# A change to a kernel

A Trainium2 kernel in raw Bass. Each change is traced through the code before it is run; then its result is given, and at the end why.

## The inputs

From the reference program:

~~~python
D_MODEL = 1024
BATCH = 1
SEQ = 1024
DEPTH = 1
MEM_LEN = 256
HEAD_DIM = 64
SWA_HEADS = 8
SWA_KV_HEADS = 2
WINDOW = 128
BLOCK = 128
N_BUCKETS = 32
MAX_DISTANCE = 128
GLA_HEADS = 4
GLA_DK = 32
GLA_DV = 64
GLA_RANK = 16
GLA_TAU = 16.0
GLA_CHUNK = 32
MEM_HEADS = 4
D_FF = 2816
EPS = 1e-6
SWA_Q_W = SWA_HEADS * HEAD_DIM
SWA_KV_W = SWA_KV_HEADS * HEAD_DIM
GLA_QK_W = GLA_HEADS * GLA_DK
GLA_V_W = GLA_HEADS * GLA_DV
MEM_Q_W = MEM_HEADS * HEAD_DIM
MIX_W = SWA_Q_W + GLA_V_W + MEM_Q_W
IN_SIZES = (SWA_Q_W, SWA_KV_W, SWA_KV_W, GLA_QK_W, GLA_QK_W, GLA_V_W, GLA_V_W, GLA_RANK, MEM_Q_W)
IN_W = SWA_Q_W + 2 * SWA_KV_W + 2 * GLA_QK_W + 2 * GLA_V_W + GLA_RANK + MEM_Q_W
kernel_name = "hymba_swa_sink_gla_memxattn_macaron"
_drawn_inputs = setup_inputs
def setup_inputs(seed: int = 0) -> dict:
    key = jax.random.key(seed)
    ks = jax.random.split(key, 24)
    L, D = DEPTH, D_MODEL
    return {
        "x": _normal(ks[0], (BATCH, SEQ, D), 1.0),
        "mem": _normal(ks[1], (BATCH, MEM_LEN, D), 1.0),
        "ffn1_norm": _gain(ks[2], (L, D)),
        "ffn1_w_gate": _normal(ks[3], (L, D, D_FF), D ** -0.5),
        "ffn1_w_up": _normal(ks[4], (L, D, D_FF), D ** -0.5),
        "ffn1_w_down": _normal(ks[5], (L, D_FF, D), D_FF ** -0.5),
        "mix_norm": _gain(ks[6], (L, D)),
        "mem_norm": _gain(ks[7], (L, D)),
        "w_in": _normal(ks[8], (L, D, IN_W), D ** -0.5),
        "w_mem_kv": _normal(ks[9], (L, D, 2 * MEM_Q_W), D ** -0.5),
        "swa_q_norm": _gain(ks[10], (L, HEAD_DIM)),
        "swa_k_norm": _gain(ks[11], (L, HEAD_DIM)),
        "swa_sinks": _normal(ks[12], (L, SWA_HEADS), 0.5),
        "rel_bias": _normal(ks[13], (N_BUCKETS, SWA_HEADS), 0.2),
        "gla_w_gate_up": _normal(ks[14], (L, GLA_RANK, GLA_QK_W), GLA_RANK ** -0.5),
        "gla_b_gate": _normal(ks[15], (L, GLA_QK_W), 0.01),
        "gla_out_norm": _gain(ks[16], (L, GLA_DV)),
        "mem_q_norm": _gain(ks[17], (L, HEAD_DIM)),
        "mem_k_norm": _gain(ks[18], (L, HEAD_DIM)),
        "w_out": _normal(ks[19], (L, MIX_W, D), MIX_W ** -0.5),
        "ffn2_norm": _gain(ks[20], (L, D)),
        "ffn2_w_gate": _normal(ks[21], (L, D, D_FF), D ** -0.5),
        "ffn2_w_up": _normal(ks[22], (L, D, D_FF), D ** -0.5),
        "ffn2_w_down": _normal(ks[23], (L, D_FF, D), D_FF ** -0.5),
    }
def setup_inputs(seed=0):
    import zlib
    import numpy as np
    out = dict(_drawn_inputs(seed))
    spreads = {}
    factors = {'mem_norm': 8.0,
     'swa_q_norm': 8.0,
     'swa_k_norm': 8.0,
     'swa_sinks': 64.0,
     'rel_bias': 13.095,
     'gla_b_gate': 43.909,
     'gla_out_norm': 11.306,
     'mem_q_norm': 8.0,
     'mem_k_norm': 8.0,
     'ffn2_norm': 3.103}
    for name, (base, spread) in spreads.items():
        noise = np.random.default_rng([zlib.crc32(name.encode()), seed]).standard_normal(out[name].shape)
        drawn = base * np.exp(spread * noise) if base else spread * noise
        out[name] = __import__('jax').numpy.asarray(drawn.astype(out[name].dtype))
    for name, factor in factors.items():
        out[name] = (out[name] * factor).astype(out[name].dtype)
    return out
~~~

## The kernel

This version passes the check below. Parts that the changes do not touch are left out, as marked.

~~~python
from contextlib import ExitStack
import itertools
import numpy as np
import concourse.bass as bass
from concourse import mybir
F32 = mybir.dt.float32
F32R = mybir.dt.float32r
U8 = mybir.dt.uint8
ALU = mybir.AluOpType
ACT = mybir.ActivationFunctionType
AX = mybir.AxisListType
P = 128
# ... lines 13 to 15 left out
HALF = 512
# ... lines 17 to 20 left out
KB = 1024
# ... lines 22 to 41 left out
HEAD_GROUPS = 4 * len(HEAD_PARTS) // 2
DOWN_STEPS = PAIRS * len(DOWN_PRODUCTS)
PROJ = ["v", "gv0", "gv1", "glr", "gk", "gq", "mv0", "mv1", "mk0", "mk1", "k",
        "q0", "q1", "q2", "q3", "mq0", "mq1", "gg0", "gg1"]
def split_product(nc, out, w_hi, w_lo, x_hi, x_lo, first, last, resumed=False):
    nc.tensor.matmul(out, w_hi, x_hi, start=first, stop=False, skip_group_check=resumed)
    nc.tensor.matmul(out, w_hi, x_lo, start=False, stop=False, skip_group_check=resumed)
    return nc.tensor.matmul(out, w_lo, x_hi, start=False, stop=last, skip_group_check=resumed)
def build(nc, x_in, mem_in, w_gate1, w_up1, w_down1, w_proj, w_mem, w_out, w_gate2, w_up2, w_down2, gains_in,
          mem_gain_in, head_gains_in, sinks_in, rel_bias_in, bucket_of_in, gate_up_in, gate_bias_in,
          masks_in, ident_in, head_ones_in, out):
    ctx = ExitStack()
    with ctx:
        sb = lambda name, shape, dt=F32: ctx.enter_context(nc.sbuf_tensor(name, shape, dt))
        sem = lambda name: ctx.enter_context(nc.semaphore(name))
        def phase(*tensors):
            with ExitStack() as stack:
# ... lines 59 to 65 stand in the diff
        head_gains = sb("head_gains", [P, 5])
        sinks = sb("sinks", [P, SWA_HEADS])
        gate_bias = sb("gate_bias", [P, P])
        head_of = sb("head_of", [P, GLA_HEADS])
        diag_of = sb("diag_of", [P, NB, GLA_HEADS])
        gate_up_w = sb("gate_up_w", [GLA_RANK, P])
        masks = sb("masks", [P, SPLITS, HEAD], U8)
        rstd_tok = sb("rstd_tok", [P, KT + 2])
        places = itertools.count()
        def place(at, *tensors):
            skip = [(f"skip{next(places)}", [P, at // 4], F32)] if at else []
            return phase(*skip, *tensors)[len(skip):]
        xT, hT_hi, hT_lo = place(0, ("xT", [P, KT, T], F32), ("hT_hi", [P, KT, T], F32R), ("hT_lo", [P, KT, T], F32R))
        qg, kg = zip(*[place((48 + 32 * i) * KB, (f"qg{i}", [P, SPLITS, P], F32), (f"kg{i}", [P, SPLITS, P], F32))
                       for i in range(2)])
        state_heads = place(55 * KB, ("state_heads", [P, GLA_HEADS, GLA_DV], F32))[0]
        tanh_of = place(87 * KB, ("tanh_of", [P, 2, P], F32))[0]
        kg_first = place(196 * KB, ("kg_first", [P, SPLITS, P], F32))[0]
        glu, rstd = place(196 * KB, ("glu", [P, NHALF, HALF], F32), ("rstd", [P, T], F32))
# ... lines 85 to 87 left out
        x_dram = nc.dram_tensor("x_dram", (D, T), F32, kind="Internal").ap()
        his, los, raws = ({}, {}), ({}, {}), ({}, {})
        for f, order in enumerate((PARTS, PARTS[4::-1] + PARTS[5:])):
            for c, r in enumerate(order):
                his[f][r], los[f][r] = place((32 + 16 * c) * KB, (f"hi{r}_{f}", [P, KK, HALF], F32R),
                                             (f"lo{r}_{f}", [P, KK, HALF], F32R))
                raws[f][r] = place((40 + 16 * c) * KB, (f"raw{r}_{f}", [P, KK, HALF], F32))[0]
            los[f]["B22"] = place(24 * KB, (f"loB22_head{f}", [P, KK, HALF], F32R))[0]
            his[f]["B12"], los[f]["B12"] = his[f][("T4", "T2")[f]], his[f]["T3"]
        raws[1]["T1"] = place(112 * KB, ("rawT1_first", [P, KK, HALF], F32))[0]
        ring8 = place(196 * KB, ("ring8", [P, 2, HALF], F32R))[0]
        ring, w_raw = place(144 * KB, ("ring", [P, RING, 2, HALF], F32R), ("w_raw", [P, 2, 4, HALF], F32))
        ring_raw = place(144 * KB, ("ring_raw", [P, RING, 2, HALF], F32))[0]
        down_raw = place(144 * KB, ("down_raw", [P, DOWN_RING, 2, HALF], F32))[0]
        down_ring = place(144 * KB, ("down_ring", [P, DOWN_RING, 2, HALF], F32R))[0]
        wd = [dict(zip(("11", "21", "22", "12"), place(32 * KB, *[(f"wd{q}", [P, PAIRS, HALF], F32)
                                                                  for q in ("11", "21", "22", "12")]))),
              dict(zip(("22", "21", "11"), place(46 * KB, *[(f"wd{q}_mirrored", [P, PAIRS, HALF], F32)
                                                            for q in ("22", "21", "11")])))]
        wd12_mirrored = (place(32 * KB, ("wd12_low", [P, 7, HALF], F32))[0],
                         place(112 * KB, ("wd12_high", [P, PAIRS - 7, HALF], F32))[0])
        G11, U11, act11 = place(188 * KB, ("G11", [P, HALF], F32), ("U11", [P, HALF], F32), ("act11", [P, HALF], F32))
        (G12, U12, G22, U22, G21, act22, act21, act12, actT1, actT2, actT3, actT4) = place(0, *[
            (n, [P, HALF], F32) for n in ("G12", "U12", "G22", "U22", "G21", "act22", "act21", "act12",
                                          "actT1", "actT2", "actT3", "actT4")])
        squares = {0: place(128 * KB, ("squares0", [P, KT, HALF], F32))[0],
                   1: place(80 * KB, ("squares1", [P, KT, HALF], F32))[0]}
        rel_bias, bucket_of = place(188 * KB, ("rel_bias", [N_BUCKETS + 1, SWA_HEADS], F32),
                                    ("bucket_of", [N_BUCKETS + 1, ROW], F32))
        bias_row = place(194 * KB, ("bias_row", [SWA_HEADS, ROW], F32))[0]
        masks_f, spans_raw = place(120 * KB, ("masks_f", [P, LEVELS, P], F32), ("spans_raw", [P, LEVELS, P], F32))
        memT, memT_hi, memT_lo = place(96 * KB, ("memT", [P, KT, MEM], F32), ("memT_hi", [P, KT, MEM], F32R),
                                       ("memT_lo", [P, KT, MEM], F32R))
        qT, mqT = place(96 * KB, ("qT", [P, 4, T], F32), ("mqT", [P, 2, T], F32))
        kT, mkT, mv, vg, gqk, log_a, ggT = place(
            144 * KB, ("kT", [P, T], F32), ("mkT", [P, 2, MEM], F32), ("mv", [P, 2, 2 * P], F32),
            ("vg", [P, NB, 3 * P], F32), ("gqk", [P, 2, T], F32), ("log_a", [P, NB, P], F32), ("ggT", [P, 2, T], F32))
        p_hi, p_lo = place(120 * KB, ("p_hi", [P, 3, D], F32R), ("p_lo", [P, 3, D], F32R))
        p_raw = place(184 * KB, ("p_raw", [P, 3, D], F32))[0]
        (PT1, spans, Pg1, A_T0, A_T1, decays, edges, k_hat_tok, state, span_end, chunk_decay, row_max, shift, sink_shift,
         sink_exp, row_sum, row_inv) = place(
            120 * KB,
            ("PT1", [P, 2, HALF], F32), ("spans", [P, SPLITS + 1, P], F32), ("Pg1", [P, 4, 2 * P], F32),
            ("A_T0", [P, GLA_HEADS, P], F32), ("A_T1", [P, GLA_HEADS, P], F32),
            ("decays", [P, SPLITS + 2, P], F32), ("edges", [P, 2, 2, P], F32), ("k_hat_tok", [P, P], F32),
            ("state", [P, GLA_DV], F32), ("span_end", [P, NB], F32), ("chunk_decay", [P, NB], F32),
# ... lines 134 to 139 stand in the diff
        ps = ctx.enter_context(nc.psum_tensor("ps", [P, 8, HALF], F32))
        BANK_X, BANK_Y, BANK_BIAS, BANK_WARM, BANK_NORM = (0, 2), (1, 3), 4, 5, 6
        WARM = 10
        DOWN_X, DOWN_Y = 4, 0
        NPROJ = len(PROJ)
        MEM_UNITS = ["mk0", "mk1", "mv0", "mv1"]
        X_UNITS = [n for n in PROJ if n not in MEM_UNITS]
        gains_scaled, masks_ready = sem("gains_scaled"), sem("masks_ready")
        mem_landed, bias_stored, bias_landed = sem("mem_landed"), sem("bias_stored"), sem("bias_landed")
        gains_landed, rel_bias_landed = sem("gains_landed"), sem("rel_bias_landed")
        bias_row_summed, bias_row_ready = sem("bias_row_summed"), sem("bias_row_ready")
        p_landed = [sem(f"p_landed{i}") for i in range(3)]
# ... lines 152 to 162 stand in the diff
            "scored probs_ready inverted scaled turned pt_ready values_done shifted sums_ready").split()]
        (biased, swa_hi_ready, swa_lo_ready, mem_y_hi_ready, mem_y_lo_ready, spans_landed, span_summed, decay_ready, q_gated,
         k_gated, edge_ready, diag_set, level_ready, level_taken, k_hat_turned, k_hat_copied, kv_ready, state_ready,
         state_spread, o_ready, o_copied) = [sem(n) for n in (
            "biased swa_hi_ready swa_lo_ready mem_y_hi_ready mem_y_lo_ready spans_landed span_summed decay_ready q_gated "
            "k_gated edge_ready diag_set level_ready level_taken k_hat_turned k_hat_copied kv_ready state_ready "
            "state_spread o_ready o_copied").split()]
        const_landed = sem("const_landed")
        const_set = sem("const_set")
        x_landed = [sem(f"x_landed{i}") for i in range(8)]
# ... lines 173 to 179 stand in the diff
        squared = sem("squared")
        sumsq_added = sem("sumsq_added")
        norm_summed = sem("norm_summed")
        norm_rooted = sem("norm_rooted")
        rstd_ready = sem("rstd_ready")
        masks_landed, span_built, spans_stored = sem("masks_landed"), sem("span_built"), sem("spans_stored")
        x_squared, x_scaled, x_normed = [sem(n) for n in "x_squared x_scaled x_normed".split()]
        part_added = {n: sem(f"part_added{n}") for n in ("T1", "T2", "T3", "T4")}
        part_hi, part_ready = sem("part_hi"), sem("part_ready")
        w_landed = [{q: sem(f"w_landed{x}_{q}") for q in ("11", "12", "21", "22")} for x in range(2)]
        w_summed, op_hi, op_ready = sem("w_summed"), sem("op_hi"), sem("op_ready")
        wd_summed = {n: sem(f"wd_summed{n}") for n in ("S1", "S2", "S3", "S4")}
        prod_done, copied, added, silued, acted, act_t = [sem(n) for n in "prod_done copied added silued acted act_t".split()]
        act_stored = {r: sem(f"act_stored{r}") for r in PARTS}
        wd_landed = {q: [sem(f"wd_landed{q}_{c}") for c in range(3)] for q in ("11", "12", "21", "22")}
        b_landed = [sem(f"b_landed{i}") for i in range(DOWN_RING // 2)]
        xr_landed = [sem(f"xr_landed{i}") for i in range(4)]
        step_done, tile_done, down_added = sem("step_done"), sem("tile_done"), sem("down_added")
# ... lines 198 to 205 left out
        def wait(eng, s, value):
            if isinstance(value, int) and value <= 0:
                return
            eng.wait_ge(s, value)
# ... lines 210 to 254 left out
        def prep_scale(dve, f, m):
            x_in_place(dve, f, 0, m)
            nc.vector.tensor_scalar(scaled_x(f, m, 0), part(xT, m, 0), gains[:, 2 * f, m:m + 1], None, ALU.mult
# ... lines 258 to 260 left out
        def prep_norm(dve, f, h, m):
# ... lines 262 to 264 left out
            if f == 0 and h == 0 and m < KK:
                dve.wait_ge(x_scaled, m + 1)
                ins = nc.vector.tensor_tensor(at, at, by, ALU.mult)
            else:
                x_in_place(dve, f, h, m)
                ins = nc.vector.scalar_tensor_tensor(out=at, in0=part(xT, m, h), scalar=gains[:, 2 * f, m:m + 1], in1=by,
                                                     op0=ALU.mult, op1=ALU.mult)
            ins.then_inc(x_normed, 1)
        def sum_t1(dve, f, j):
            dve.wait_ge(x_normed, x_normed_count(f, 1, j))
            nc.vector.tensor_tensor(part_raw(f, "T2", j), part_raw(f, "T3", j), part_raw(f, "T1", j), ALU.subtract
                                    ).then_inc(part_added["T1"], 1)
        def sum_t3(dve, f, j):
# ... lines 278 to 280 left out
            nc.vector.tensor_tensor(part_raw(f, "T3", j), part_raw(f, "B22", j), part_raw(f, "T3", j), ALU.subtract
                                    ).then_inc(part_added["T3"], 1)
        def sum_t2(dve, f, j):
# ... lines 284 to 286 left out
            nc.vector.tensor_tensor(part_raw(f, "B22", j), part_raw(f, "B22", j), part_raw(f, "T2", j), ALU.subtract
                                    ).then_inc(part_added["T2"], 1)
        def sum_t4(dve, f, j):
            dve.wait_ge(part_added["T2"], f * KK + j + 1)
            nc.vector.tensor_tensor(part_raw(f, "T4", j), part_raw(f, "T4", j), part_raw(f, "B22", j), ALU.subtract
# ... lines 292 to 294 left out
        def split_hi(act, f, r, j):
# ... lines 296 to 301 left out
            nc.scalar.activation(part_hi_of(f, r, j), part_source(f, r, j), ACT.Copy).then_inc(part_hi, 1)
        def split_lo(dve, f, r, j):
# ... lines 304 to 310 left out
            nc.vector.tensor_tensor(part_lo_of(f, r, j), part_source(f, r, j), part_hi_of(f, r, j).bitcast(F32), ALU.subtract
# ... lines 312 to 314 left out
        def head_op_hi(act, f, u):
# ... lines 316 to 319 left out
            nc.scalar.activation(unit_slot(u)[:, 0, :], w_of(x, q), ACT.Copy).then_inc(op_hi, 1)
        def head_op_lo(dve, f, u):
            q, x = UNITS[u]
            dve.wait_ge(op_hi, Base(f).head_op + u + 1)
            nc.vector.tensor_tensor(unit_slot(u)[:, 1, :], w_of(x, q), unit_slot(u)[:, 0, :].bitcast(F32), ALU.subtract
# ... lines 325 to 368 left out
        def head_gated(dve, f, h, a, at, out_):
# ... lines 370 to 375 left out
            nc.vector.tensor_tensor(out_[:], ps[:, pair_bank(h, a, 1), :], at[:], ALU.mult).then_inc(acted, 1)
# ... lines 377 to 398 left out
        def split_op_hi(act, f, i, e):
# ... lines 400 to 407 left out
            nc.scalar.activation(ring[:, e % RING, 0, :], op_source(e), ACT.Copy).then_inc(op_hi, 1)
        def split_op_lo(dve, f, i, e):
            b = Base(f)
            wait(dve, op_hi, b.op + OPS * i + e + 1)
            nc.vector.tensor_tensor(ring[:, e % RING, 1, :], op_source(e), ring[:, e % RING, 0, :].bitcast(F32),
                                    ALU.subtract).then_inc(op_ready, 1)
# ... lines 414 to 418 left out
        def w_sums_early(pool, f, i):
            b = Base(f)
            for x in range(2):
                wait(pool, w_landed[x]["21"], 16 * (b.pair + i + 1))
                wait(pool, op_ready, b.op + OPS * i + x + 1)
                nc.gpsimd.tensor_tensor(w_of(x, "11"), w_of(x, "11"), w_of(x, "21"), ALU.subtract).then_inc(w_summed, 1)
# ... lines 425 to 429 left out
        def w_sums_s2(pool, f, i):
            b = Base(f)
            for x in range(2):
                wait(pool, w_summed, b.w_sum + 8 * i + 3 + x)
                nc.gpsimd.tensor_tensor(w_of(x, "21"), w_of(x, "22"), w_of(x, "11"), ALU.subtract).then_inc(w_summed, 1)
        def w_sums_s4(pool, f, i):
            b = Base(f)
            for x in range(2):
                wait(pool, w_summed, b.w_sum + 8 * i + 5 + x)
                wait(pool, op_ready, b.op + OPS * i + 2 + x + 1)
                nc.gpsimd.tensor_tensor(w_of(x, "12"), w_of(x, "12"), w_of(x, "21"), ALU.subtract).then_inc(w_summed, 1)
        def act_sums(pool, f, i):
            n = Base(f).pair + i
            for c, (name, out_, a, b_) in enumerate((("T1", actT1, act12, act11), ("T2", actT2, act22, actT1),
# ... lines 444 to 450 left out
                nc.gpsimd.tensor_tensor(out_[:], a[:], b_[:], ALU.subtract).then_inc(act_t, 1)
# ... lines 452 to 504 left out
        def ffn_scalar(act, f):
            b = Base(f)
            def copy_x(i, x, done, dst, free):
# ... lines 508 to 512 left out
                nc.scalar.activation(dst[:], ps[:, BANK_X[x], :], ACT.Copy).then_inc(copied, 1)
# ... lines 514 to 589 left out
        def ffn_vector(dve, f):
# ... lines 591 to 596 left out
            def gated(i, out_, u, g, n_added, n_silu, name, n_t):
# ... lines 598 to 604 left out
                nc.vector.tensor_tensor(out_[:], u, g[:], ALU.mult).then_inc(acted, 1)
# ... lines 606 to 721 left out
        def down_op_hi(act, f, k):
# ... lines 723 to 730 left out
            nc.scalar.activation(down_ring[:, down_slot(k), 0, :], down_source(f, k), ACT.Copy).then_inc(op_hi, 1)
        def down_op_lo(dve, f, k):
            dve.wait_ge(op_hi, Base(f).down_op + k + 1)
            nc.vector.tensor_tensor(down_ring[:, down_slot(k), 1, :], down_source(f, k),
                                    down_ring[:, down_slot(k), 0, :].bitcast(F32), ALU.subtract).then_inc(op_ready, 1)
        def down_s3(dve, f, j):
            dve.wait_ge(wd_landed["21"][piece(j)], wd_count(f, piece(j)))
            dve.wait_ge(op_ready, Base(f).down_op + 2 * j + 1)
            nc.vector.tensor_tensor(wd_tile(f, "11", j), wd_tile(f, "11", j), wd_tile(f, "21", j), ALU.subtract
                                    ).then_inc(wd_summed["S3"], 1)
        def down_s24(dve, f, j):
# ... lines 742 to 746 left out
            nc.vector.tensor_tensor(raw, wd_tile(f, "22", j), wd_tile(f, "11", j), ALU.subtract).then_inc(wd_summed["S2"], 1)
            dve.wait_ge(wd_summed["S2"], Base(f).wd_sum + j + 1)
            dve.wait_ge(op_ready, Base(f).down_op + 2 * (PAIRS + j) + 1)
            nc.vector.tensor_tensor(wd_tile(f, "12", j), wd_tile(f, "12", j), raw, ALU.subtract).then_inc(wd_summed["S4"], 1)
# ... lines 751 to 761 left out
        def down_add(dve, f, p, n, mh, h, bank, j):
# ... lines 763 to 773 left out
            nc.vector.scalar_tensor_tensor(out=dst, in0=ps[:, bank + j, :], scalar=0.5, in1=dst,
                                           op0=ALU.mult, op1=ALU.add).then_inc(down_added, 1)
# ... lines 776 to 857 left out
        def load_x(sp, f, mh, h):
            src = (x_in, x_dram)[f].rearrange("(m p) t -> p m t", p=P)
            sp.dma_start(xT[:, 4 * mh:4 * mh + 4, h * HALF:(h + 1) * HALF],
                         src[:, 4 * mh:4 * mh + 4, h * HALF:(h + 1) * HALF]).then_inc(xr_landed[2 * mh + h], 16)
# ... lines 862 to 897 left out
        def spans_pool(pool):
# ... lines 899 to 905 left out
            for l in range(SPLITS):
                c = P >> (l + 1)
                mid = lower(at, l)[:, :, c - 1:c].to_broadcast([P, HEAD // c, c])
                nc.gpsimd.tensor_tensor(upper(spans_raw[:, l, :], l), upper(at, l), mid, ALU.subtract).then_inc(span_built, 1)
                nc.gpsimd.tensor_tensor(lower(spans_raw[:, l, :], l), mid, lower(at, l), ALU.subtract).then_inc(span_built, 1)
# ... lines 911 to 946 left out
        def norm_hi(act, n, m, h):
# ... lines 948 to 950 left out
            nc.scalar.activation(part(hT_hi, m, h), part(xT, m, h), ACT.Copy,
# ... lines 952 to 963 left out
        def norm_square(act, n, m, h):
# ... lines 965 to 976 left out
            nc.scalar.activation(glu[:, c % 2, :], part(xT, m, h), ACT.Square).then_inc(squared, 1)
        def norm_vector(dve, n, m, h):
            dve.wait_ge(h_hi_ready, split_count(n, m, h))
            dve.wait_ge(op_ready, Base(0).down_op + 2 * 6 * PAIRS)
            nc.vector.scalar_tensor_tensor(out=part(hT_lo, m, h), in0=part(xT, m, h), scalar=gains[:, n, m:m + 1],
                                           in1=part(hT_hi, m, h).bitcast(F32), op0=ALU.mult,
                                           op1=ALU.subtract).then_inc(h_ready, 1)
        def norm_pool(pool, n):
            started = set()
            for m, h in square_steps(n):
# ... lines 987 to 993 left out
                if h not in started:
                    started.add(h)
                    nc.gpsimd.tensor_scalar(acc, glu[:, c % 2, :], 1.0, 1.0, ALU.mult, ALU.mult).then_inc(sumsq_added, 1)
# ... lines 997 to 999 left out
        def unit_sync(sp, u):
            wait(sp, p_ready, u - 2)
            n = PROJ[u] if u < NPROJ else None
            if n is None:
                src = w_out[(u - NPROJ) * P:(u - NPROJ + 1) * P, :]
            elif n in MEM_UNITS:
                i = MEM_UNITS.index(n)
                src = w_mem[i * P:(i + 1) * P, :]
            else:
                i = X_UNITS.index(n)
                src = w_proj[i * P:(i + 1) * P, :]
            sp.dma_start(p_raw[:, u % 3, :], src).then_inc(p_landed[u % 3], 16)
        def unit_free(u):
            return last_group[u - 3] if u >= 3 else 0
        def unit_scalar(act, u):
# ... lines 1015 to 1026 left out
            nc.scalar.activation(p_hi[:, s, :], p_raw[:, s, :], ACT.Copy).then_inc(p_hi_ready, 1)
        def unit_vector(dve, u, engine=None):
# ... lines 1029 to 1035 left out
            (engine or nc.vector).tensor_tensor(p_lo[:, s, :], p_raw[:, s, :], p_hi[:, s, :].bitcast(F32),
                                    ALU.subtract).then_inc(p_ready, 1)
# ... lines 1038 to 1062 left out
                                             for h in range(NHALF)]
        def normed_at(i):
            n, h = normed[i]
            cols = slice(h * HALF, (h + 1) * HALF)
            if n[:2] == "mk":
                return mkT[:, int(n[2]), :], head_gains[:, 3:4]
            if n[:2] == "mq":
                return mqT[:, int(n[2]), cols], head_gains[:, 2:3]
            if n[0] == "q":
                return qT[:, int(n[1]), cols], head_gains[:, 0:1]
            return kT[:, cols], head_gains[:, 1:2]
        def width(i):
            return MEM if normed[i][0][:2] == "mk" else HALF
        GLA_OUT = len(normed)
        def head_buffer(i, w):
            return {GLA_OUT: qT[:, 0, 0:w], GLA_OUT + 1: qT[:, 1, 0:w]}.get(i, glu[:, i % 2, 0:w])
        def head_bank(i, w):
# ... lines 1080 to 1092 stand in the diff
                                 scale=1.0 / HEAD).then_inc(head_rooted, 1)
        def head_norm(dve, i, at, gain, w):
            dve.wait_ge(head_rooted, i + 1)
            bank = head_bank(i, w)
            nc.vector.reciprocal(bank, bank).then_inc(head_inverted, 1)
            dve.wait_ge(head_inverted, i + 1)
            nc.vector.scalar_tensor_tensor(out=at, in0=at, scalar=gain, in1=bank, op0=ALU.mult, op1=ALU.mult
                                           ).then_inc(head_normed, 1)
        DELAY = 2
        def proj_bank(i):
            return i % 4 if i < NG - 2 else 6 + i - (NG - 2)
        def delayed(i):
            if i - DELAY < 0:
                return None
            n, h = groups[i - DELAY]
            if n == "glr":
                return ("gate", h)
# ... lines 1110 to 1112 left out
        def proj_tensor(pe):
            for i, (n, h) in enumerate(groups):
# ... lines 1115 to 1120 left out
                if i == NG - 2:
                    pe.wait_ge(diag_taken, 1)
                if i == NG - 1:
                    spans_of(pe, 0)
                    pe.wait_ge(proj_taken, NG - 2)
                    pe.wait_ge(head_normed, len(normed))
# ... lines 1127 to 1165 left out
                                             ones[:, 0:1], start=(k == 0), stop=(k == KT - 1))
                    for k in range(KT):
                        mm = nc.tensor.matmul(ps[:, 4, 0:MEM], ones[:, :], memT[:, k, :], start=(k == 0),
                                              stop=(k == KT - 1))
                    mm.then_inc(mem_summed, 1)
                small = delayed(i)
                if small and small[0] == "gate":
                    g = small[1]
                    pe.wait_ge(proj_taken, gi[("glr", g)] + 1)
                    pe.wait_ge(mem_normed, 3)
                    for t in range(4):
                        mm = nc.tensor.matmul(ps[:, 4 + g, t * P:(t + 1) * P], glu[0:GLA_RANK, g, t * P:(t + 1) * P],
                                              gate_up_w[:, :], start=True, stop=True)
                    mm.then_inc(gate_ready, 1)
                elif small:
                    j = small[1]
                    if j < 2:
                        pe.wait_ge(gate_summed, 2)
# ... lines 1184 to 1190 stand in the diff
                    mm.then_inc(diag_summed, 1)
        def mem_split_scalar(act):
            act.wait_ge(mem_landed, 16)
            for k in range(KT):
                nc.scalar.activation(memT_hi[:, k, :], memT[:, k, :], ACT.Copy,
                                     scale=mem_gain[:, k:k + 1]).then_inc(mem_hi_ready, 1)
        def mem_split_vector(dve):
            for k in range(KT):
                dve.wait_ge(mem_hi_ready, k + 1)
                nc.vector.scalar_tensor_tensor(out=memT_lo[:, k, :], in0=memT[:, k, :], scalar=mem_gain[:, k:k + 1],
                                               in1=memT_hi[:, k, :].bitcast(F32), op0=ALU.mult,
                                               op1=ALU.subtract).then_inc(mem_lo_ready, 1)
        def proj_scalar(act):
            mem_split_scalar(act)
            act.wait_ge(tok_summed, 1)
            nc.scalar.activation(ps[:, 5, 0:KT], ps[:, 5, 0:KT], ACT.Sqrt, bias=eps[:, 0:1],
                                 scale=1.0 / D).then_inc(mem_rooted, 1)
# ... lines 1208 to 1213 stand in the diff
                if i == NB - 1:
                    act.wait_ge(mem_summed, 1)
                    nc.scalar.activation(ps[:, 5, KT:KT + 2], ps[:, 5, KT:KT + 2], ACT.Sqrt, bias=eps[:, 0:1],
                                         scale=1.0 / D).then_inc(mem_rooted, 1)
                    nc.scalar.activation(ps[:, 4, 0:MEM], ps[:, 4, 0:MEM], ACT.Sqrt, bias=eps[:, 0:1],
                                         scale=1.0 / D).then_inc(mem_rooted, 1)
                if (n, h) in normed:
                    j = normed.index((n, h))
                    act.wait_ge(proj_taken, i + 1)
                    if j == 0:
                        act.wait_ge(gate_ready, 2)
                    head_square(act, j, normed_at(j)[0], width(j))
                small = delayed(i)
                if small and small[0] == "gate":
                    g = small[1]
                    bank = ps[:, 4 + g, :]
                    act.wait_ge(gate_min, g + 1)
                    nc.scalar.activation(bank, bank, ACT.Abs).then_inc(gate_log, 1)
                    act.wait_ge(gate_log, 3 * g + 1)
                    nc.scalar.activation(bank, bank, ACT.Exp, scale=-1.0).then_inc(gate_log, 1)
                    act.wait_ge(gate_log, 3 * g + 2)
                    nc.scalar.activation(bank, bank, ACT.Ln, bias=ones[:, 0:1]).then_inc(gate_log, 1)
                elif small:
                    head_root(act, small[1], width(small[1]))
        def proj_vector(dve):
# ... lines 1239 to 1242 left out
            for i, (n, h) in enumerate(groups):
# ... lines 1244 to 1261 left out
                if n == "v":
                    ins = nc.vector.tensor_scalar(vg[:, h, :], bank[:, 0:3 * P], rstd_tok[:, h:h + 1], None, ALU.mult)
                elif n == "mv":
                    ins = nc.vector.tensor_scalar(mv[:, h, :], bank[:, 0:2 * P], rstd_tok[:, KT + h:KT + h + 1], None,
                                                  ALU.mult)
                elif n in ("mk0", "mk1"):
                    ins = nc.vector.tensor_tensor(mkT[:, int(n[2]), :], bank[:, 0:MEM], memT[:, 0, :], ALU.mult)
                elif n == "gq":
                    ins = nc.vector.scalar_tensor_tensor(out=gqk[:, 0, cols], in0=bank, scalar=float(GLA_DK) ** -0.5,
                                                         in1=rstd[:, cols], op0=ALU.mult, op1=ALU.mult)
                elif n == "glr":
                    ins = nc.vector.tensor_tensor(glu[0:GLA_RANK, h, :], bank[0:GLA_RANK, :],
                                                  rstd[0:GLA_RANK, cols], ALU.mult)
                else:
                    at = {"gk": lambda: gqk[:, 1, cols], "k": lambda: kT[:, cols],
                          "g": lambda: ggT[:, int(n[2]), cols], "m": lambda: mqT[:, int(n[2]), cols],
                          "q": lambda: qT[:, int(n[1]), cols]}
                    dst = at[n if n in at else n[0]]()
                    ins = nc.vector.tensor_tensor(dst, bank, rstd[:, cols], ALU.mult)
                ins.then_inc(proj_taken, 1)
                small = delayed(i)
                if small and small[0] == "gate":
# ... lines 1284 to 1287 left out
                    nc.vector.tensor_tensor(of, of, gate_bias[:].unsqueeze(1).to_broadcast([P, 4, P]), ALU.add
                                            ).then_inc(gate_biased, 1)
                    dve.wait_ge(gate_biased, g + 1)
                    nc.vector.tensor_scalar(la, of, 0.0, None, ALU.min).then_inc(gate_min, 1)
                    dve.wait_ge(gate_log, 3 * g + 3)
                    dve.wait_ge(gate_min, g + 1)
                    nc.vector.tensor_tensor(la, la, of, ALU.subtract).then_inc(gate_summed, 1)
                elif small:
                    at, gain = normed_at(small[1])
                    head_norm(dve, small[1], at, gain, width(small[1]))
                if i == gi[("q0", 0)]:
                    dve.wait_ge(diag_summed, 1)
                    nc.vector.tensor_copy(diag_of[:].rearrange("p t h -> p (t h)"), ps[:, 6, 0:NB * GLA_HEADS]
                                          ).then_inc(diag_taken, 1)
# ... lines 1302 to 1338 left out
        def spans_of(pe, n):
            wait(pe, pt_ready, unit_count(0, n - 1))
            if n == 0:
                pe.wait_ge(spans_landed, 16)
                pe.wait_ge(gate_summed, 2)
# ... lines 1344 to 1347 left out
        def bias_max(dve, u, n):
# ... lines 1349 to 1358 left out
            nc.vector.tensor_scalar(shift[:, hs], row_max[:, hs], -1.0, None, ALU.mult).then_inc(shifted, 1)
            own = sinks[:].rearrange("p (g u j) -> p g u j", g=2, u=2)[:, :, u, :]
            two = lambda t: t[:, hs].rearrange("p (g j) -> p g j", g=2)
            nc.vector.tensor_tensor(two(sink_shift), own, two(row_max), ALU.subtract
                                    ).then_inc(shifted, 1)
        def gate_edges(dve, n):
# ... lines 1365 to 1367 left out
            nc.vector.tensor_tensor(edges[:, n % 2, :, :], decays[:, SPLITS:SPLITS + 2, :], gqk[:, :, blk(n)], ALU.mult
# ... lines 1369 to 1376 left out
        def mix_tensor(pe):
# ... lines 1378 to 1399 left out
            def turn(u, n):
# ... lines 1401 to 1407 left out
                for kt in key_tiles(n, u):
                    for i in range(4):
                        tr = nc.tensor.transpose(ps[:, TURN_BANK[u] + kt, i * P:(i + 1) * P],
                                                 P_of[u][:, i, kt * P:(kt + 1) * P], ident[:, :])
                tr.then_inc(turned, 1)
            def turn_k_hat(n):
                pe.wait_ge(edge_ready, n + 1)
                pe.wait_ge(level_taken, SPLITS * (n + 1))
                nc.tensor.transpose(ps[:, VALUE_BANK, 0:P], edges[:, n % 2, 1, :], ident[:, :]).then_inc(k_hat_turned, 1)
# ... lines 1417 to 1457 left out
            for n in range(NB):
# ... lines 1459 to 1468 left out
                else:
                    pe.wait_ge(probs_ready, probs_count(2, n))
                    head_sum(pe, GLA_OUT, HALF)
                    head_sum(pe, GLA_OUT + 1, HALF)
# ... lines 1473 to 1487 left out
        def mix_scalar(act):
            def gate_decays(n):
# ... lines 1490 to 1494 left out
                nc.scalar.activation(total, ps[:, SPAN_BANK + 1, HALF - 1:HALF], ACT.Copy, scale=1.0 / GLA_TAU
# ... lines 1496 to 1520 left out
            def pt_copy(u, n):
# ... lines 1522 to 1530 left out
                nc.scalar.activation(PT[u][:, at, :], ps[:, TURN_BANK[u] + tiles[0]:TURN_BANK[u] + 2, :], ACT.Copy
                                     ).then_inc(pt_ready, 1)
            def k_hat_copy(n):
                act.wait_ge(k_hat_turned, n + 1)
                wait(act, kv_ready, n)
                nc.scalar.activation(k_hat_tok[:], ps[:, VALUE_BANK, 0:P], ACT.Copy).then_inc(k_hat_copied, 1)
            def o_copy(n):
                act.wait_ge(o_ready, n + 1)
                nc.scalar.activation(gqk[:, :, blk(n)], ps[:, O_BANK, 0:2 * P].rearrange("p (j t) -> p j t", j=2), ACT.Copy
                                     ).then_inc(o_copied, 1)
            def out_gate(n):
                wait(act, out_gate_ready, n)
                nc.scalar.activation(tanh_of[:], ggT[:, :, blk(n)], ACT.Tanh, scale=0.5).then_inc(out_gate_tanh, 1)
            def first_square(c):
                act.wait_ge(o_copied, NB // 2)
                act.wait_ge(scored, unit_count(1, NB // 2 - 1))
                head_square(act, GLA_OUT + c, gla_item(c)[2], HALF)
            def swa_hi(n):
                act.wait_ge(values_done, unit_count(1, n))
                nc.scalar.activation(hT_hi[:, 0:4, blk(n)], ps[:, VALUE_BANK, :].rearrange("p (j t) -> p j t", j=4), ACT.Copy
                                     ).then_inc(swa_hi_ready, 1)
            def mem_hi(n):
                act.wait_ge(values_done, unit_count(2, n))
                nc.scalar.activation(hT_hi[:, 6:8, blk(n)], ps[:, O_BANK, 2 * P:4 * P].rearrange("p (j t) -> p j t", j=2),
                                     ACT.Copy).then_inc(mem_y_hi_ready, 1)
            gate_decays(0)
            exps(0, 0)
            for n in range(NB):
# ... lines 1559 to 1565 left out
                else:
                    unit_scalar(act, NPROJ)
                    out_gate(n)
                    for c in range(2):
                        head_root(act, GLA_OUT + c, HALF)
# ... lines 1571 to 1580 left out
        def mix_vector(dve):
# ... lines 1582 to 1590 left out
            def gate_q(n):
                dve.wait_ge(decay_ready, 4 * n + 2)
                wait(dve, level_ready, n - 1)
                nc.vector.tensor_tensor(qg[n % 2][:], decays[:, 0:SPLITS, :],
                                        gqk[:, 0, blk(n)].unsqueeze(1).to_broadcast([P, SPLITS, P]), ALU.mult
# ... lines 1596 to 1609 left out
            def update_state(n):
# ... lines 1611 to 1615 left out
                nc.vector.scalar_tensor_tensor(out=state[:], in0=state[:], scalar=chunk_decay[:, n:n + 1],
                                               in1=ps[:, VALUE_BANK, P:P + GLA_DV], op0=ALU.mult, op1=ALU.add
                                               ).then_inc(state_ready, 1)
            def gate_out(n):
                dve.wait_ge(out_gate_tanh, n + 1)
                nc.vector.scalar_tensor_tensor(out=ggT[:, :, blk(n)], in0=tanh_of[:], scalar=1.0, in1=ggT[:, :, blk(n)],
                                               op0=ALU.add, op1=ALU.mult).then_inc(out_gate_ready, 1)
            def swa_lo(n):
                dve.wait_ge(swa_hi_ready, n + 1)
                nc.vector.tensor_tensor(hT_lo[:, 0:4, blk(n)], ps[:, VALUE_BANK, :].rearrange("p (j t) -> p j t", j=4),
                                        hT_hi[:, 0:4, blk(n)].bitcast(F32), ALU.subtract).then_inc(swa_lo_ready, 1)
            def mem_lo(n):
                dve.wait_ge(mem_y_hi_ready, n + 1)
                nc.vector.tensor_tensor(hT_lo[:, 6:8, blk(n)],
                                        ps[:, O_BANK, 2 * P:4 * P].rearrange("p (j t) -> p j t", j=2),
                                        hT_hi[:, 6:8, blk(n)].bitcast(F32), ALU.subtract).then_inc(mem_y_lo_ready, 1)
# ... lines 1632 to 1659 left out
        def mix_pool(pool):
            def set_diagonal(n):
                wait(pool, o_ready, n - 1)
                nc.gpsimd.tensor_tensor(A_T[n % 2][:], ident[:].unsqueeze(1).to_broadcast([P, GLA_HEADS, P]),
                                        diag_of[:, n, :].unsqueeze(2).to_broadcast([P, GLA_HEADS, P]), ALU.mult
                                        ).then_inc(diag_set, 1)
            def gate_k(n):
                pool.wait_ge(decay_ready, 4 * n + 2)
                wait(pool, level_ready, n - 1)
                nc.gpsimd.tensor_tensor(kg_of(n)[:], decays[:, 0:SPLITS, :],
                                        gqk[:, 1, blk(n)].unsqueeze(1).to_broadcast([P, SPLITS, P]), ALU.mult
                                        ).then_inc(k_gated, 1)
            def scale(u, n):
                pool.wait_ge(inverted, unit_count(u, n))
                at = band(n) if u < 2 else slice(0, MEM)
                for i in range(4):
                    p = P_of[u][:, i, at]
                    nc.gpsimd.tensor_scalar(p, p, row_inv[:, 4 * u + i:4 * u + i + 1], 1.0, ALU.mult, ALU.mult
                                            ).then_inc(scaled, 1)
            def spread_state(n):
                pool.wait_ge(state_ready, n + 1)
                pool.wait_ge(o_ready, n + 1)
                nc.gpsimd.tensor_tensor(state_heads[:], state[:].unsqueeze(1).to_broadcast([P, GLA_HEADS, GLA_DV]),
                                        head_of[:].unsqueeze(2).to_broadcast([P, GLA_HEADS, GLA_DV]), ALU.mult
                                        ).then_inc(state_spread, 1)
            pool.wait_ge(head_summed, len(normed))
# ... lines 1686 to 1689 left out
            pool.wait_ge(diag_taken, 1)
# ... lines 1691 to 1701 left out
        def gla_item(c):
            j, h = c % 2, c // 2
            cols = slice(h * HALF, (h + 1) * HALF)
            return j, cols, gqk[:, j, cols]
        def gla_hi(act, c):
            j, cols, at = gla_item(c)
            act.wait_ge(gla_gated, c + 1)
            nc.scalar.activation(hT_hi[:, 4 + j, cols], at, ACT.Copy).then_inc(gla_hi_ready, 1)
        def gla_norm(dve, c):
            j, cols, at = gla_item(c)
            head_norm(dve, GLA_OUT + c, at, head_gains[:, 4:5], HALF)
            dve.wait_ge(head_normed, GLA_OUT + c + 1)
            dve.wait_ge(out_gate_ready, NB // 2 * (c // 2 + 1))
            nc.vector.tensor_tensor(at, at, ggT[:, j, cols], ALU.mult).then_inc(gla_gated, 1)
        def gla_lo(dve, c):
            j, cols, at = gla_item(c)
            dve.wait_ge(gla_hi_ready, c + 1)
            nc.vector.tensor_tensor(hT_lo[:, 4 + j, cols], at, hT_hi[:, 4 + j, cols].bitcast(F32),
                                    ALU.subtract).then_inc(gla_lo_ready, 1)
        def out_bank(g):
            return (g + 2) % 4
        def out_tensor(pe):
# ... lines 1724 to 1741 left out
            for g in range(4):
                if g in (2, 3):
                    pe.wait_ge(head_normed, GLA_OUT + g - 1)
                product(g, attention)
                if g == 0:
                    pe.wait_ge(pt_ready, unit_count(2, NB - 1))
                    head_sum(pe, GLA_OUT + 2, HALF)
                    head_sum(pe, GLA_OUT + 3, HALF)
# ... lines 1750 to 1759 left out
        def out_scalar(act):
            square = lambda c: head_square(act, GLA_OUT + c, gla_item(c)[2], HALF)
            root = lambda c: head_root(act, GLA_OUT + c, HALF)
# ... lines 1763 to 1837 left out
        def _(sp):
# ... lines 1839 to 1845 left out
            for dst, src in consts:
                sp.dma_start(dst, src).then_inc(const_landed, 16)
# ... lines 1848 to 1872 left out
                        load_w(sp, 1, 1, q, 0)
            sp.wait_ge(p_ready, NPROJ + KT)
            for q in ("21", "22"):
                load_w(sp, 1, 1, q, 0)
            for i in range(2 * KT):
                spill_x(sp, i)
            ffn_sync(sp, 1)
            y_sync(sp)
        @block.gpsimd
        def _(pool):
            nc.gpsimd.memset(eps[:], EPS).then_inc(const_set, 1)
            nc.gpsimd.memset(ones[:], 1.0).then_inc(const_set, 1)
            nc.gpsimd.memset(rel_bias[:], MASKED).then_inc(const_set, 1)
            pool.wait_ge(bias_row_ready, 1)
            pool.dma_start(bias_dram.rearrange("(h p u) -> h p u", h=SWA_HEADS, p=P),
                           bias_row[:].unsqueeze(1).to_broadcast([SWA_HEADS, P, ROW])).then_inc(bias_stored, 16)
            ffn_pool(pool, 0)
# ... lines 1890 to 1896 stand in the diff
            ffn_pool(pool, 1)
        @block.scalar
        def _(act):
            act.dma_start(gains[:], gains_in).then_inc(gains_landed, 16)
            act.wait_ge(const_set, 3)
            act.dma_start(rel_bias[0:N_BUCKETS, :], rel_bias_in).then_inc(rel_bias_landed, 16)
            act.dma_start(bucket_of[:], bucket_of_in).then_inc(rel_bias_landed, 16)
            nc.scalar.activation(rstd_tok[:, 0:1], eps[:], ACT.Sqrt)
            def square(m, h):
                act.wait_ge(x_landed[4 * h + m // 2], 16)
                nc.scalar.activation(squares[h][:, m, :], part(xT, m, h), ACT.Square).then_inc(x_squared, 1)
            def hi(f, r):
                for j in range(KK):
                    split_hi(act, f, r, j)
            def ops(f, *us):
                for u in us:
                    head_op_hi(act, f, u)
# ... lines 1914 to 1939 left out
        def _(dve):
# ... lines 1941 to 1970 left out
            for c, by in ((0, float(HEAD) ** -0.5), (2, float(HEAD) ** -0.5), (4, 0.5)):
                nc.vector.tensor_scalar(head_gains[:, c:c + 1], head_gains[:, c:c + 1], by, None,
                                        ALU.mult).then_inc(gains_scaled, 1)
            nc.vector.tensor_reduce(head_of[:], ident[:].rearrange("p (h d) -> p h d", d=GLA_DK), AX.X, ALU.add
# ... lines 1975 to 2026 left out
def kernel(**inputs):
# ... lines 2028 to 2044 left out
    arrays = {
# ... lines 2046 to 2062 left out
        "ident": np.eye(P, dtype=np.float32),
        "head_ones": np.kron(np.eye(2, dtype=np.float32), np.ones((HEAD, HEAD), np.float32)),
# ... lines 2065 to 2075 left out
~~~

## The check

Each version is built for the chip and then run in the instruction-level simulator with its race detector on. The run must end, and the outputs must be finite and agree with the reference within bounds. A version can fail by a data race, a semaphore race, a deadlock, NaN or inf, wrong values, a read of memory that it has not written, or a refusal by the build. The simulator fills memory that was never written with NaN and refuses most reads of bytes that still belong to an earlier tile. The race detector takes semaphore waits and drains, with what follows from them, as order. Queue order serves between TensorE's matmuls and transposes, except in the row-tile case below; on another engine it does not order a compute instruction's write after an earlier compute instruction's read, whatever the distance. It also counts as data races, when nothing orders them, two engines on one PSUM bank and 32-partition quadrant, reads included; two matmuls from different row tiles of one tiling mode into one bank and quadrant; and two Pool instructions in which different Q7 cores both read or both write the same 16 partitions, the cores being counted from each operand's start partition. A wait on an engine's compute instruction covers its earlier compute instructions. Most reads of SBUF or PSUM bytes last written under another tensor's name are refused, padding included.

## Change 1, to the kernel above

~~~diff
--- before.py
+++ after.py
@@ -59,7 +59,8 @@
                 return [stack.enter_context(nc.sbuf_tensor(name, shape, dt)) for name, shape, dt in tensors]
         ident = sb("ident", [P, P])
         ones = sb("ones", [P, P])
-        head_ones = sb("head_ones", [P, P])
+        head_ones_raw = phase(("head_ones_raw", [P, P], F32))[0]
+        head_ones = sb("head_ones", [P, P], F32R)
         eps = sb("eps", [P, 1])
         gains = sb("gains", [P, 3, KT])
         mem_gain = sb("mem_gain", [P, KT])
@@ -134,6 +135,8 @@
             ("row_max", [P, 8], F32), ("shift", [P, 12], F32), ("sink_shift", [P, 8], F32),
             ("sink_exp", [P, 8], F32), ("row_sum", [P, 12], F32), ("row_inv", [P, 12], F32))
         A_T = (A_T0, A_T1)
+        square_hi = place(180 * KB, ("square_hi", [P, 2, HALF], F32R))[0]
+        square_lo = place(196 * KB, ("square_lo", [P, 2, HALF], F32R))[0]
         bias, Pg0 = place(184 * KB, ("bias", [P, SWA_HEADS, 2 * P], F32), ("Pg0", [P, 4, 2 * P], F32))
         P_of = [Pg0[:], Pg1[:], rstd[:].rearrange("p (h k) -> p h k", h=4)]
         PT = (glu, PT1, glu)
@@ -152,11 +155,11 @@
         p_hi_ready = sem("p_hi_ready")
         p_ready = sem("p_ready")
         (tok_summed, proj_ready, proj_taken, mem_hi_ready, mem_lo_ready, mem_split, mem_summed, mem_rooted, mem_normed, gate_ready,
-         gate_biased, gate_min, gate_log, gate_summed, diag_product, diag_summed, diag_taken, head_squared, head_summed,
+         gate_biased, gate_min, gate_log, gate_summed, pool_product, diag_summed, diag_taken, head_squared, head_summed,
          head_rooted, head_normed, out_gate_tanh, out_gate_ready, out_added, gla_gated, gla_hi_ready, gla_lo_ready, state_cleared,
          head_inverted) = [sem(n) for n in (
             "tok_summed proj_ready proj_taken mem_hi_ready mem_lo_ready mem_split mem_summed mem_rooted mem_normed gate_ready "
-            "gate_biased gate_min gate_log gate_summed diag_product diag_summed diag_taken head_squared head_summed "
+            "gate_biased gate_min gate_log gate_summed pool_product diag_summed diag_taken head_squared head_summed "
             "head_rooted head_normed out_gate_tanh out_gate_ready out_added gla_gated gla_hi_ready gla_lo_ready state_cleared "
             "head_inverted").split()]
         scored, probs_ready, inverted, scaled, turned, pt_ready, values_done, shifted, sums_ready = [sem(n) for n in (
@@ -173,7 +176,7 @@
         consts = [(mem_gain[:], mem_gain_in), (head_gains[:], head_gains_in),
                   (sinks[:], sinks_in.rearrange("(a n) -> a n", a=1).to_broadcast([P, SWA_HEADS])),
                   (gate_bias[:], gate_bias_in.rearrange("n a -> a n").to_broadcast([P, P])), (gate_up_w[:], gate_up_in),
-                  (ident[:], ident_in), (head_ones[:], head_ones_in)]
+                  (ident[:], ident_in), (head_ones_raw[:], head_ones_in)]
         NCONST = len(consts)
         h_hi_ready = sem("h_hi_ready")
         h_ready = sem("h_ready")
@@ -1080,13 +1083,27 @@
             return ps[:, {GLA_OUT: 0, GLA_OUT + 1: 1}.get(i, 4 + i % 2), 0:w]
         def head_square(act, i, src, w):
             wait(act, head_summed, i - 1)
+            if i < GLA_OUT:
+                nc.scalar.activation(square_hi[:, i % 2, 0:w], src, ACT.Square).then_inc(head_squared, 1)
             nc.scalar.activation(head_buffer(i, w), src, ACT.Square).then_inc(head_squared, 1)
+        def squared_count(i):
+            return 2 + i + min(i + 1, GLA_OUT)
+        def head_square_lo(pool, i, w):
+            pool.wait_ge(head_squared, squared_count(i))
+            nc.gpsimd.tensor_tensor(square_lo[:, i % 2, 0:w], head_buffer(i, w), square_hi[:, i % 2, 0:w].bitcast(F32),
+                                    ALU.subtract).then_inc(pool_product, 1)
         def head_sum(pe, i, w):
-            pe.wait_ge(head_squared, i + 1)
-            if i < GLA_OUT:
-                wait(pe, head_normed, i - 1)
-            nc.tensor.matmul(head_bank(i, w), head_ones[:, :], head_buffer(i, w), start=True,
-                             stop=True).then_inc(head_summed, 1)
+            if i >= GLA_OUT:
+                pe.wait_ge(head_squared, squared_count(i))
+                nc.tensor.matmul(head_bank(i, w), head_ones[:, :].bitcast(F32), head_buffer(i, w), start=True,
+                                 stop=True).then_inc(head_summed, 1)
+                return
+            wait(pe, head_normed, i - 1)
+            pe.wait_ge(head_squared, squared_count(i))
+            nc.tensor.matmul(head_bank(i, w), head_ones[:, :], square_hi[:, i % 2, 0:w], start=True, stop=False)
+            pe.wait_ge(pool_product, i + 2)
+            nc.tensor.matmul(head_bank(i, w), head_ones[:, :], square_lo[:, i % 2, 0:w], start=False, stop=True
+                             ).then_inc(head_summed, 1)
         def head_root(act, i, w):
             act.wait_ge(head_summed, i + 1)
             nc.scalar.activation(head_bank(i, w), head_bank(i, w), ACT.Sqrt, bias=eps[:, 0:1],
@@ -1184,7 +1201,7 @@
                     head_sum(pe, j, width(j))
                 if i == gi[("k", 1)]:
                     pe.wait_ge(gains_scaled, 4)
-                    pe.wait_ge(diag_product, 1)
+                    pe.wait_ge(pool_product, 1)
                     for t in range(NB):
                         mm = nc.tensor.matmul(ps[:, 6, t * GLA_HEADS:(t + 1) * GLA_HEADS], ggT[:, 0, blk(t)], head_of[:, :],
                                               start=True, stop=True)
@@ -1208,6 +1225,7 @@
             norm_root(act, 1)
             act.wait_ge(mem_lo_ready, KT)
             nc.scalar.activation(memT[:], memT[:], ACT.Square).then_inc(mem_split, 3)
+            nc.scalar.activation(head_ones[:], head_ones_raw[:], ACT.Copy).then_inc(head_squared, 1)
             for i, (n, h) in enumerate(groups):
                 for u in prefetch.get(i, []):
                     unit_scalar(act, u)
@@ -1890,7 +1908,9 @@
             spans_pool(pool)
             norm_pool(pool, 1)
             pool.wait_ge(proj_taken, gi[("gq", 1)] + 1)
-            nc.gpsimd.tensor_tensor(ggT[:, 0, :], gqk[:, 0, :], gqk[:, 1, :], ALU.mult).then_inc(diag_product, 1)
+            nc.gpsimd.tensor_tensor(ggT[:, 0, :], gqk[:, 0, :], gqk[:, 1, :], ALU.mult).then_inc(pool_product, 1)
+            for i in range(GLA_OUT):
+                head_square_lo(pool, i, width(i))
             mix_pool(pool)
             norm_pool(pool, 2)
             pool.wait_ge(gla_lo_ready, 4)
~~~

### Trace

1. The diff, hunk by hunk.
 - `head_ones_raw` is a `phase` tensor, and `head_ones` becomes F32R, each 512 bytes a partition.
 - `square_hi` goes at 180 KB and `square_lo` at 196 KB, each [P, 2, 512] F32R, 4 KB.
 - The semaphore `diag_product` is renamed `pool_product`.
 - The constant DMA now targets `head_ones_raw`.
 - `head_square` gains a hi write for i < GLA_OUT. `squared_count` and `head_square_lo` are new. `head_sum` becomes two F32R matmuls for i < GLA_OUT and one F32 matmul above that.
 - The diagonal wait in PE takes the new name.
 - ACT copies `head_ones_raw` to `head_ones`, incrementing `head_squared`.
 - Pool runs GLA_OUT subtractions after the diagonal product.

2. Head ones. `phase` closes its stack before `head_ones` is allocated, so the two probably share bytes. The only writer of the raw name is the constant DMA; the only printed reader is the ACT copy, elementwise and in place.
 Has the DMA landed when ACT reads? The line just before the copy is `act.wait_ge(mem_lo_ready, KT)`. DVE makes that increment reading `mem_gain`, another of the `consts` on the same `const_landed`. DMAs finish in no fixed order, so a sound wait for any one of them needs the full 16 * NCONST. The DVE wait itself is in left-out lines, but the printed use of `mem_gain` and `ident` needs it, and ACT inherits it.
 PE first reads `head_ones` after a `head_squared` wait that counts the copy.

3. Space at 180 KB. The tuple at 144 KB runs kT 144-148, mkT 148-150, mv 150-152, vg 152-164, gqk 164-172, log_a 172-176, ggT 176-184. So `square_hi` covers exactly `ggT[:, 1, :]`. `p_raw` starts at 184. The diagonal product uses `ggT[:, 0, :]`, at 176-180, which is clear of it.
 Does the gg1 projection overwrite a live `square_hi`? Going by `PROJ` there are 8 v groups, then glr, gk, gq, mv at 2 each, mk0, mk1, k 2, q 8, mq 4, gg 4: NG = 36. The normed items are 2 + 2 + 8 + 4 = 16, so GLA_OUT = 16. The last, mq1 half 1, is group 31; with DELAY = 2 its `head_sum(15)` is issued in iteration 33. The gg1 groups are 34 and 35. DVE drains group 34 only after PE's products of 34, issued after `head_sum(15)`. The Trainium skill's TensorE page states that matmuls start and complete in program order, so that increment covers the read of `square_hi[:, 1]`. The Pool read is covered too, because the last matmul waited for `pool_product`. The margin is one iteration, and it holds.

4. Earlier owners of 180-184 KB are FFN staging rings. ACT's first hi write follows `act.wait_ge(proj_taken, i + 1)` for mk0, which comes after PE's projection products and therefore after every FFN-1 matmul that read those rings. The printed FFN-2 weight loads come after `p_ready` has passed NPROJ + KT, beyond the projections. This closes.

5. Space at 196 KB. `glu` is 2 * 512 * 4 = 4 KB at 196-200, so `square_lo[:, i % 2]` lies on `head_buffer(i)` byte for byte; `rstd` begins at 200. The Pool subtraction reads glu and writes square_lo over the same elements, an in-place operation from partition 0 in which each core keeps its own 16 partitions.
 Who reads these bytes under which name? PE reads `square_lo`, which Pool wrote. Next use of the slot is an ACT write of `glu` for i + 2, read afterwards as `glu`. For width 256 (mk), only 0:256 is written and read.
 In the mix phase `kg_first` and PT overlay the region: Pool starts mix behind `pool.wait_ge(head_summed, len(normed))`, and ACT has passed `head_root(15)`, which waits for `head_summed` 16.

6. Counts for `head_squared`. The copy makes 1. Item 0 makes 2 and 3, and `squared_count(0)` = 2 + 0 + 1 = 3. Item 7 ends at 17 = 2 + 7 + 8. Item 15 ends at 33 = 2 + 15 + 16. Item 16 does one write: 34 = 2 + 16 + 16. Item 19 gives 37 = 2 + 19 + 16. All agree, and every increment is from ACT.
 For `pool_product`, the diagonal gives 1, item 0 gives 2 and item 15 gives 17; PE waits i + 2. Every increment is from Pool, so no other instruction can satisfy the wait.

7. Slot reuse on ACT. Item 2 waits `head_summed` 1, so PE's second matmul of item 0 is complete, and with it Pool's read of hi and glu. Items 0 and 1 skip that wait, but item 0 has `act.wait_ge(gate_ready, 2)`, which closes PE's reads of the glr values in glu. DVE later normalises `at` in place after `head_rooted`, itself after both ACT squares through the PE wait. No unordered pair appears.

8. PSUM. For i < GLA_OUT, `head_bank(i)` is bank 4 + i % 2. The first matmul has start=True, stop=False; the second start=False, stop=True over the same columns. Between them PE issues only a wait, so no other group's clear intervenes in that bank. Before the first, `wait(pe, head_normed, i - 1)` frees the bank from item i - 2, and items 0 and 1 keep `pe.wait_ge(gate_summed, 2)`. ACT and DVE touch the bank only after `head_summed`, given by the second matmul.

9. Could Pool block the cycle? Pool enters the subtractions after `proj_taken` for gq half 1, which precedes mk0. Item i needs only ACT's squares. ACT's item i needs `head_sum(i - 2)`, issued by PE in the iteration of item i's own group after its product. That sum needs Pool item i - 2, already squared. At k half 1, PE wants `pool_product` 1, the first Pool increment. `mix_pool` already began with a wait for all head sums, so nothing it supplies is delayed beyond that. No cycle forms.

10. Operands and values. The new subtraction takes SBUF F32 views and writes F32R; Pool touches no PSUM. `unit_vector` has the same operand form for p_lo. Both operands of each matmul are F32R, and the GLA branch bitcasts the weights to F32 against an F32 buffer. The weights are zeros and ones, exact under rounding, so hi plus lo retains the square to about the precision of the other split products.

11. The riskiest access is `square_hi` over `ggT[:, 1, :]`, closed by PE order between `head_sum(15)` in iteration 33 and the products of group 34. The in-place `square_lo` over `glu` is closed by `head_summed`. What remains is unseen lines, such as another use of `head_ones`. The forecast is a pass.

Verdict before the run: it passes the check (chance of passing: 84 in 100).

### Result

The version passed the check. It also gave the right result on a Trainium2 chip.

## Why change 1 passed

A near version read memory that it had not written, or went out of bounds:

~~~text
RuntimeError: Attempt to read data for sbuf tensor head_ones (id: 9) accessed memory that's potentially conflicting with
  - head_ones_raw (line 59, 
~~~

From that version to this one:

~~~diff
--- before.py
+++ after.py
@@ -1088,5 +1088,5 @@
             nc.scalar.activation(head_buffer(i, w), src, ACT.Square).then_inc(head_squared, 1)
         def squared_count(i):
-            return i + 1 + min(i + 1, GLA_OUT)
+            return 2 + i + min(i + 1, GLA_OUT)
         def head_square_lo(pool, i, w):
             pool.wait_ge(head_squared, squared_count(i))
@@ -1096,5 +1096,5 @@
             if i >= GLA_OUT:
                 pe.wait_ge(head_squared, squared_count(i))
-                nc.tensor.matmul(head_bank(i, w), head_ones_raw[:, :], head_buffer(i, w), start=True,
+                nc.tensor.matmul(head_bank(i, w), head_ones[:, :].bitcast(F32), head_buffer(i, w), start=True,
                                  stop=True).then_inc(head_summed, 1)
                 return
@@ -1226,4 +1226,5 @@
             act.wait_ge(mem_lo_ready, KT)
             nc.scalar.activation(memT[:], memT[:], ACT.Square).then_inc(mem_split, 3)
+            nc.scalar.activation(head_ones[:], head_ones_raw[:], ACT.Copy).then_inc(head_squared, 1)
             for i, (n, h) in enumerate(groups):
                 for u in prefetch.get(i, []):
~~~

The new pair `head_ones_raw` and `head_ones` was the likeliest place to break. `phase` frees the raw tensor before `head_ones` is allocated, and the message confirms that the two conflict. The constant DMA writes these bytes only under the raw name, while PE reads `head_ones`.

The deciding rule is the check's: most reads of bytes last written under another tensor's name are refused, PE's matmul reads of `head_ones` here among them. `nc.scalar.activation(head_ones[:], head_ones_raw[:], ACT.Copy).then_inc(head_squared, 1)` rewrites them under the name that PE reads. `return 2 + i + min(i + 1, GLA_OUT)` counts that increment: item 0 waits for 3, which is the copy plus two squares.

The near version lacked the copy. Its F32R matmuls read `head_ones`, never written, hence the message naming both tensors. Its GLA branch read `head_ones_raw`; after the copy that would be the stale name, so it became `head_ones[:, :].bitcast(F32)`. What the near version would compute on a chip was not run.

The other overlays hold by waits. `square_hi` covers `ggT[:, 1, :]`; slot 0 is last read by `head_sum(14)` in PE iteration 32 and overwritten by group 34, slot 1 by `head_sum(15)` in iteration 33 and group 35. The Trainium skill's TensorE page has matmuls complete in program order. `square_lo` overwrites `glu` behind `head_squared`, and ACT's next write of `glu` stands behind `head_summed`.

The trace in hindsight. The forecast was right. Step 2 decided it, finding the copy between the DMA's name and PE's; step 6 checked its count.

Step 3 is false in "The margin is one iteration": group 34 writes the bytes of `square_hi[:, 0]`, last read in iteration 32, and group 35 those of `square_hi[:, 1]`, last read in iteration 33, so each margin is two. Step 2 is false in "The line just before the copy is `act.wait_ge(mem_lo_ready, KT)`": the `memT` Square stands between.

Step 4 is false in "The printed FFN-2 weight loads come after `p_ready` has passed NPROJ + KT": one printed `load_w(sp, 1, 1, q, 0)` stands above `sp.wait_ge(p_ready, NPROJ + KT)`, inside a loop whose head is left out, and only the later one stands below it.

Step 2's DMA count, step 4's earlier owners of 180-184 KB and the order of that early load rest on left-out lines. The passing run shows no fault from them in the simulator, and it settles step 11's doubt about another use of `head_ones`. The message settles step 2's "probably share bytes".

To carry over. When a constant is staged under a second tensor name over the same bytes, check that an instruction rewrites it under the name each later reader uses, and that semaphore waits or drains, with what follows from them, order every reader after that write.
